# A change to a kernel

A Trainium2 kernel in raw Bass for eight cores. Each change is traced through the code before it is run; then its result is given, and at the end why.

## The inputs

From the reference program:

~~~python
D_MODEL = 1024
BATCH = 1
SEQ = 512
DEPTH = 1
GRID_W = 64
CTX_LEN = 256
N_HEADS = 8
QK_NOPE_DIM = 128
ROPE_DIM = 64
V_HEAD_DIM = 128
QK_HEAD_DIM = QK_NOPE_DIM + ROPE_DIM
Q_LORA_RANK = 256
KV_LORA_RANK = 128
ROPE_BASE = 10000.0
ATTN_SCALE = QK_HEAD_DIM ** -0.5
Q_BLOCK = 128
POOL_WINDOWS = (2, 4, 8, 16)
POOL_GROUPS = 4
POOL_WIDTH = D_MODEL
POOL_GROUP_DIM = POOL_WIDTH // POOL_GROUPS
N_BRANCHES = 2
KV_IN = KV_LORA_RANK + ROPE_DIM
Q_OFF = KV_IN
POOL_OFF = Q_OFF + Q_LORA_RANK
GATE_OFF = POOL_OFF + POOL_WIDTH
IN_WIDTH = GATE_OFF + N_BRANCHES * D_MODEL
PEER_HEADS = 8
N_KEYS = 128
N_EXPERTS = N_KEYS * N_KEYS
PEER_QDIM = 256
PEER_HALF = PEER_QDIM // 2
PEER_TOPK = 16
TOKEN_CHUNK = 128
EPS = 1e-6
kernel_name = "hybrid_mla_pool_peer_dit_block"
_drawn_inputs = setup_inputs
def setup_inputs(seed: int = 0) -> dict:
    key = jax.random.key(seed)
    ks = jax.random.split(key, 22)
    f32 = jnp.float32
    def nrm(k, shape, scale):
        return jax.random.normal(k, shape, f32) * scale
    def gain(k, shape):
        return 1.0 + 0.1 * jax.random.normal(k, shape, f32)
    return {
        "x": nrm(ks[0], (BATCH, SEQ, D_MODEL), 1.0),
        "c": nrm(ks[1], (BATCH, D_MODEL), 1.0),
        "ctx": nrm(ks[2], (BATCH, CTX_LEN, D_MODEL), 1.0),
        "c_ctx": nrm(ks[3], (D_MODEL,), 1.0),
        "w_ada": nrm(ks[4], (DEPTH, D_MODEL, 6 * D_MODEL), 0.5 * D_MODEL ** -0.5),
        "b_ada": nrm(ks[5], (DEPTH, 6 * D_MODEL), 0.01),
        "g_mix_pre": gain(ks[6], (DEPTH, D_MODEL)),
        "g_mix_post": gain(ks[7], (DEPTH, D_MODEL)),
        "g_ffn_pre": gain(ks[8], (DEPTH, D_MODEL)),
        "g_ffn_post": gain(ks[9], (DEPTH, D_MODEL)),
        "w_in": nrm(ks[10], (DEPTH, D_MODEL, IN_WIDTH), D_MODEL ** -0.5),
        "g_q_lora": gain(ks[11], (DEPTH, Q_LORA_RANK)),
        "w_uq": nrm(ks[12], (DEPTH, Q_LORA_RANK, N_HEADS * QK_HEAD_DIM), Q_LORA_RANK ** -0.5),
        "g_kv_lora": gain(ks[13], (DEPTH, KV_LORA_RANK)),
        "w_ukv": nrm(ks[14], (DEPTH, KV_LORA_RANK, N_HEADS * (QK_NOPE_DIM + V_HEAD_DIM)), KV_LORA_RANK ** -0.5),
        "w_pool": nrm(ks[15], (DEPTH, POOL_GROUPS, POOL_GROUP_DIM, POOL_GROUP_DIM), POOL_GROUP_DIM ** -0.5),
        "pool_scale": gain(ks[16], (DEPTH, POOL_WIDTH)),
        "w_out": nrm(ks[17], (DEPTH, D_MODEL, D_MODEL), D_MODEL ** -0.5),
        "peer_wq": nrm(ks[18], (DEPTH, D_MODEL, PEER_HEADS * PEER_QDIM), D_MODEL ** -0.5),
        "peer_keys": nrm(ks[19], (DEPTH, 2, N_KEYS, PEER_HALF), PEER_HALF ** -0.5),
        "peer_u": nrm(ks[20], (DEPTH, N_EXPERTS, D_MODEL), D_MODEL ** -0.5),
        "peer_v": nrm(ks[21], (DEPTH, N_EXPERTS, D_MODEL), D_MODEL ** -0.5),
    }
def setup_inputs(seed=0):
    import zlib
    import numpy as np
    out = dict(_drawn_inputs(seed))
    spreads = {}
    factors = {'g_q_lora': 3.154}
    for name, (base, spread) in spreads.items():
        noise = np.random.default_rng([zlib.crc32(name.encode()), seed]).standard_normal(out[name].shape)
        drawn = base * np.exp(spread * noise) if base else spread * noise
        out[name] = __import__('jax').numpy.asarray(drawn.astype(out[name].dtype))
    for name, factor in factors.items():
        out[name] = (out[name] * factor).astype(out[name].dtype)
    return out
~~~

## The kernel

This version passes the check below. Parts that the changes do not touch are left out, as marked.

~~~python
import concourse.bass as bass
from concourse import mybir
from contextlib import ExitStack
F32 = mybir.dt.float32
U32 = mybir.dt.uint32
ALU = mybir.AluOpType
ACT = mybir.ActivationFunctionType
AX = mybir.AxisListType
CORES = 8
P = 128
D = 1024
KC = D // P
T = 512
C = 256
KEYS = T + C
KT = KEYS // P
LT = T // P
OWN = T // CORES
PAD = 8
SPAN = OWN + 2 * PAD
MINE = slice(PAD, PAD + OWN)
H = 8
LAT = 128
ROPE = 64
KV_W = LAT + ROPE
QDIM = 192
SCALE = float(QDIM) ** -0.5
WINDOWS = (2, 4, 8, 16)
PH = 8
HG = PH // 2
NK = 128
TOPK = 16
SLOTS = HG * TOPK
EPS = 1e-6
CHUNK = 2 * D
QUARTER = P // 4
LOWEST = -3.0e38
COLS = {"b_ada": 48, "g_mix_pre": KC, "g_mix_post": KC, "g_ffn_pre": KC, "g_ffn_post": KC,
        "g_q": 2, "g_kv": 1, "eps": 1, "quarter": 2}
COL_AT = {}
_n = 0
for _k, _w in COLS.items():
    COL_AT[_k] = _n
    _n += _w
NCOLS = _n
TABLES = {"rot_cos": LT * ROPE // 2, "rot_sin": LT * ROPE, "rot_q": 3 * ROPE // 2}
TAB_AT = {}
_n = 0
for _k, _w in TABLES.items():
    TAB_AT[_k] = _n
    _n += _w
NTAB = _n
SAME = {"iota": TOPK, "inv_count": len(WINDOWS) * OWN, "inside": SPAN}
SAME_AT = {}
_n = 0
for _k, _w in SAME.items():
    SAME_AT[_k] = _n
    _n += _w
NSAME = _n
NROWS = P + D // 2 + NSAME
_ORDER = ("ada_mix*8 w_lora w_gate*2 uq*2 ada_rows uk w_gate*2 ada_rows w_gate*2 ada_rows w_gate*2 ada_rows "
          "ada_rows w_poolx*2 ada_rows w_poolx*2 ada_rows uv w_pool ada_rows w_out*2 ada_rows w_out*2 ada_rows*3 wq*8 "
          "ada_rows*4")
def _stream():
    seen, stream = {}, []
    for item in _ORDER.split():
        name, _, n = item.partition("*")
        for _ in range(int(n or 1)):
            stream.append((name, seen.get(name, 0), "dve" if name == "ada_rows" else "pe"))
            seen[name] = seen.get(name, 0) + 1
    return stream
STREAM = _stream()
AT = {(n, i): at for at, (n, i, _) in enumerate(STREAM)}
X_BEFORE = [1, 2, 4, 6]
ROUTE_BEFORE = [0, 4, 16, 32]
AT_ONCE = SLOTS - 6
def _use_count(at):
    return sum(1 for _, _, e in STREAM[:at + 1] if e == STREAM[at][2])
class Steps:
    def __init__(self, eng, sem):
        self.eng, self.sem, self.n = eng, sem, 0
    def add(self, ins):
        ins.then_inc(self.sem, 1)
        self.n = self.n + 1
    def sync(self):
        self.eng.wait_ge(self.sem, self.n)
    def link(self, ins):
        self.add(ins)
        self.sync()
def build(nc, a, out):
    ctx = ExitStack()
    with ctx:
        arena_bytes = nc.sbuf_bytes_remaining // 64 * 64
        ctx.enter_context(nc.sbuf_tensor("arena", [P, arena_bytes // 4], F32))
        base = nc.sbuf_base - arena_bytes
        class Region:
            def __init__(self, at):
                self.at = at
            def __call__(self, name, shape, dt=F32):
                n = 4
                for s in shape[1:]:
                    n *= s
                n = (n + 31) // 32 * 32
                assert self.at + n <= arena_bytes, (name, self.at + n, arena_bytes)
                t = nc.alloc_sbuf_tensor_at(name, list(shape), dt, offset=base + self.at)
                self.at += n
                return t
        sb = Region(0)
        ident = sb("ident", [P, P])
        ones = sb("ones", [P, P])
        cols = sb("cols", [P, NCOLS])
        tab = sb("tab", [P, NTAB])
        same = sb("same", [P, NSAME])
        fold = sb("fold", [P, 2 * OWN])
        keys = sb("keys", [P, 2, NK])
        cond = sb("cond", [P, KC, 2])
        silu = sb("silu", [P, KC, QUARTER])
        scale_row = sb("scale_row", [P, D // 2])
        silu_row = sb("silu_row", [P, D])
        modc = sb("modc", [P, KC, 2, 2])
        a_mix = sb("a_mix", [P, KC, 2])
        modf_raw = sb("modf_raw", [P, 4 * KC])
        modf = sb("modf", [P, 4 * KC])
        gcol_mix = sb("gcol_mix", [P, KC])
# ... lines 125 to 150 left out
        EARLY = sb.at
        x_t = sb("x_t", [P, KC, KEYS])
        LATE_END = sb.at
        START = sb.at
        w_kv = sb("w_kv", [P, KC, KV_W])
        w_kva = sb("w_kva", [P, KC, 2, KV_W])
        START_END = sb.at
# ... lines 158 to 184 left out
        RING_AT = sb.at
# ... lines 186 to 238 left out
        RING = (arena_bytes - RING_AT) // (4 * CHUNK)
        ring = [sb(f"ring{b}", [P, CHUNK]) for b in range(RING)]
        ps = ctx.enter_context(nc.psum_tensor("ps", [P, 8, 512], F32))
        def bank(n, w=512):
            return ps[:, n, 0:w]
        def banks2(n, w):
            return ps[:, n:n + 2, :].rearrange("p a b -> p (a b)")[:, 0:w]
        def tiles(n, w=OWN):
            return ps[:, n, 0:KC * w].rearrange("p (k t) -> p k t", t=w)
        def col(name, n=0):
            return cols[:, COL_AT[name] + n:COL_AT[name] + n + 1]
        def colv(name):
            return cols[:, COL_AT[name]:COL_AT[name] + COLS[name]]
        def table(name):
            return tab[:, TAB_AT[name]:TAB_AT[name] + TABLES[name]]
        def alike(name):
            return same[:, SAME_AT[name]:SAME_AT[name] + SAME[name]]
        def chunk(name, i, parts):
            w = a[name].shape[2]
            return ring[AT[name, i] % RING][:, 0:w].rearrange("p (a b) -> p a b", a=parts)
        def sem(name):
            return ctx.enter_context(nc.semaphore(name))
# ... lines 261 to 266 left out
        rows_in = [sem(f"rows_in{b}") for b in range(RING)]
        pe_used, dve_used, v_used = sem("pe_used"), sem("dve_used"), sem("v_used")
        dve_step, act_step, pool_step = sem("dve_step"), sem("act_step"), sem("pool_step")
        ones_ready, silu_ready, silu_row_done = map(
            sem, ("ones_ready", "silu_ready", "silu_row_done"))
        silu_spread, silu_row_ready = sem("silu_spread"), sem("silu_row_ready")
        sq_ready, sq_added, x_std_ready, xn_ready = map(sem, ("sq_ready", "sq_added", "x_std_ready", "xn_ready"))
        x_rs_ready = sem("x_rs_ready")
# ... lines 275 to 310 left out
        NCH = len(STREAM)
        def wait_free(eng, at):
            before = at - RING
            if before < 0:
                return
            if before >= NCH:
                eng.wait_ge(v_used, before - NCH + 1)
            else:
                eng.wait_ge(pe_used if STREAM[before][2] == "pe" else dve_used, _use_count(before))
        def wait_chunk(eng, name, i):
            at = AT[name, i]
            eng.wait_ge(ring_in[at % RING], 16 * (at // RING + 1))
        def wait_used(eng, name, i):
            eng.wait_ge(pe_used, _use_count(AT[name, i]))
        block = ctx.enter_context(nc.Block())
        @block.sync
        def _(sp):
            for at, (name, i, _) in enumerate(STREAM):
                if at == 1:
                    sp.dma_start(w_kv[:, :, :], a["w_kv"]).then_inc(kv_w_in, 16)
                if at in X_BEFORE:
                    b = X_BEFORE.index(at)
                    sp.dma_start(x_t[:, 2 * b:2 * b + 2, :].rearrange("p k t -> p (k t)"), a["x_t"][b]).then_inc(x_in[b], 16)
                wait_free(sp, at)
# ... lines 335 to 395 left out
        def _(act):
            step = Steps(act, act_step)
            f = nc.scalar.activation
            act.dma_start(cond[:, :, :], a["cond"]).then_inc(cond_in, 16)
            act.dma_start(same_rows[0:2, :], a["rows"]).then_inc(rows_loaded, 16)
            act.dma_start(cols[:, :], a["cols"]).then_inc(cols_in, 16)
            act.wait_ge(ones_ready, 1)
# ... lines 403 to 407 left out
            def square(k):
                act.wait_ge(x_in[k // 2], 16)
                if k >= 2:
                    act.wait_ge(sq_added, max(k - 1, 2))
                f(sq_x[k % 2][:, :], x_t[:, k, :], ACT.Square).then_inc(sq_ready, 1)
            def mod_copy(k):
                wait_used(act, "ada_mix", k)
                if k >= 2:
                    act.wait_ge(mod_done, k - 1)
                f(mod_row[k % 2][:, :], bank(5 + k % 2, 2 * P), ACT.Copy).then_inc(mod_rows_ready, 1)
            def modulate(k):
                act.wait_ge(xn_ready, 1)
                act.wait_ge(a_mix_ready, k + 1)
                f(h_own[:, k, :], h_own[:, k, :], ACT.Identity, scale=a_mix[:, k, 0:1],
                  bias=modc[:, k, 0, 0:1]).then_inc(h_ready, 1)
# ... lines 423 to 426 left out
            for k in range(KC):
                mod_copy(k)
                if k == 2:
                    act.dma_start(tab[:, :], a["tab"]).then_inc(table_in, 16)
                    act.dma_start(keys[:, :, :], a["keys"]).then_inc(keys_in, 16)
                if k + 1 in X_BEFORE:
                    b = X_BEFORE.index(k + 1)
                    square(2 * b)
                    square(2 * b + 1)
# ... lines 436 to 441 left out
            for at in (0, QUARTER):
                f(shift_kv[at:at + 1, 0:LAT], ps[at:at + 1, 2, 2 * KV_W:2 * KV_W + LAT], ACT.Copy).then_inc(shift_kv_ready, 1)
                f(shift_kv[at:at + 1, LAT:], ps[at:at + 1, 3, 2 * KV_W:2 * KV_W + ROPE], ACT.Copy).then_inc(shift_kv_ready, 1)
            wait_used(act, "w_lora", 0)
            f(cq_tok[:, :], bank(0, P), ACT.Copy).then_inc(cq_tok_ready, 1)
            act.wait_ge(cq_turned, 1)
            f(cq_sq[:, :, :], bank(1, 2 * OWN).rearrange("p (a t) -> p a t", t=OWN), ACT.Square).then_inc(cq_sq_ready, 1)
            for t in range(KT):
                act.wait_ge(kv_copied, t // 2 + 1)
                step.add(f(prob[0][:, t * LAT:(t + 1) * LAT], kv_sb[:, t, 0:LAT], ACT.Square, accum_out=kv_ss[:, t:t + 1]))
            act.wait_ge(cq_sum_done, 1)
            f(tok_std[:, :], bank(7, OWN), ACT.Sqrt, scale=0.5 / P, bias=col("eps")).then_inc(cq_std_ready, 1)
# ... lines 454 to 456 left out
            f(ckv_t[:, :], banks2(2, KEYS), ACT.Copy).then_inc(ckv_t_ready, 1)
            wait_used(act, "uq", 1)
            f(qn_tok[:, :], bank(0), ACT.Copy).then_inc(qn_tok_ready, 1)
            act.wait_ge(q_heads_turned, 1)
            f(qn[:, :], bank(2), ACT.Copy).then_inc(qn_ready, 1)
            def prob_exp(qt):
                act.wait_ge(max_ready, qt + 1)
                f(prob[qt][:, :], banks2(2 * (qt % 2), KEYS), ACT.Exp, bias=nmax[:, qt:qt + 1],
                  accum_out=rsum[:, qt:qt + 1]).then_inc(exp_ready, 1)
            def pt_copy(qt):
                act.wait_ge(pt_turned, qt + 1)
                f(p_t[:, :, qt * P:(qt + 1) * P], banks2(4, KEYS).rearrange("p (k q) -> p k q", q=P),
                  ACT.Copy).then_inc(pt_even, 1)
# ... lines 470 to 475 left out
            for n in range(2):
                wait_used(act, "w_gate", 4 * n + 3)
                f(gates[:, n, :], bank(6 + n), ACT.Sigmoid).then_inc(gates_ready, 1)
            wait_used(act, "w_poolx", 3)
            f(pool_tok[:, :], bank(6), ACT.Copy).then_inc(pool_tok_ready, 1)
            act.wait_ge(pool_turned, 1)
            f(pooled[:, :, :], tiles(7), ACT.Copy).then_inc(pooled_ready, 1)
            act.wait_ge(mrg_turned, 1)
            f(mrg[:, :, :], tiles(3), ACT.Copy).then_inc(mrg_ready, 1)
            wait_used(act, "w_out", 3)
            f(y_tok[:, :], bank(4), ACT.Copy).then_inc(y_tok_ready, 1)
            act.wait_ge(y_turned, 1)
# ... lines 488 to 494 left out
            def route_copies(hg):
                wait_used(act, "wq", 2 * hg + 1)
                f(q_tok[hg % 2][:, :, :], bank(2 + hg % 2, 2 * P).rearrange("p (a t) -> p a t", t=P),
                  ACT.Copy).then_inc(q_tok_ready, 1)
                act.wait_ge(q_turned, hg + 1)
                f(q_t[hg % 2][:, :, :], bank(4 + hg % 2, 2 * P).rearrange("p (a t) -> p a t", t=P),
                  ACT.Copy).then_inc(q_t_ready, 1)
                act.wait_ge(sc_done, hg + 1)
                f(s_sb[hg][:, :, :], bank(6 + hg % 2, 2 * NK).rearrange("p (a n) -> p a n", n=NK),
                  ACT.Copy).then_inc(sc_copied, 1)
            def gate_e(hg):
                act.wait_ge(logits_ready, hg + 1)
                f(gate[:, hg, :], gate[:, hg, :], ACT.Exp, accum_out=gsum[:, hg:hg + 1]).then_inc(gate_exp, 1)
            route_copies(0)
            act.wait_ge(hf_turned, 1)
            f(hf_tok[:, :], banks2(0, D), ACT.Copy).then_inc(hf_tok_ready, 1)
            route_copies(1)
            route_copies(2)
            route_copies(3)
            for s in range(SLOTS):
                if s in ROUTE_BEFORE:
                    gate_e(ROUTE_BEFORE.index(s))
                act.wait_ge(dot_ready, s + 1)
                f(gel[:, s:s + 1], dot[:, s:s + 1], ACT.Gelu).then_inc(gelu_ready, 1)
                if s == SLOTS - 8:
                    act.wait_ge(final_rows_done, 1)
                    f(x_mid_tok[:, :], bank(4), ACT.Copy).then_inc(final_rows_ready, 1)
                    f(gcol_row[:, :], bank(5), ACT.Copy).then_inc(final_rows_ready, 1)
            f(spare[:, 2:3], col("eps"), ACT.Sqrt)
            act.wait_ge(v_used, SLOTS)
            f(y_sq.rearrange("p k t -> p (k t)"), bank(2), ACT.Square, accum_out=o_ss[:, :]).then_inc(o_sq_ready, 1)
            act.wait_ge(o_sum_done, 1)
            f(o_std[:, :], bank(3, 1), ACT.Sqrt, scale=1.0 / D, bias=col("eps")).then_inc(o_std_ready, 1)
        @block.vector
        def _(dve):
            step = Steps(dve, dve_step)
            v = nc.vector
            bada = colv("b_ada")
            def per_token(t):
                return t.unsqueeze(1).to_broadcast([P, KC, OWN])
            def per_feature(t):
                return t.unsqueeze(2).to_broadcast([P, KC, OWN])
            dve.wait_ge(silu_ready, 1)
            v.tensor_copy(silu_bc[:, :, :], silu[:, :, 0:1].to_broadcast([P, KC, P])).then_inc(silu_spread, 1)
            dve.wait_ge(ident_ready, 1)
            for n in range(2):
                v.tensor_tensor(fold[:, n * OWN:(n + 1) * OWN], ident[:, 0:OWN], ident[:, OWN:2 * OWN],
                                ALU.add).then_inc(fold_ready, 1)
            dve.wait_ge(silu_row_done, 1)
            v.tensor_copy(silu_row[:, :], banks2(2, D)).then_inc(silu_row_ready, 1)
            def add_squares(k):
                dve.wait_ge(sq_ready, k + 1)
                if k == 1:
                    v.tensor_tensor(sq_all[:, :], sq_x[0][:, :], sq_x[1][:, :], ALU.add).then_inc(sq_added, 2)
                else:
                    dve.wait_ge(sq_added, k)
                    v.tensor_tensor(sq_all[:, :], sq_all[:, :], sq_x[k % 2][:, :], ALU.add).then_inc(sq_added, 1)
            dve.wait_ge(cols_in, 16)
            for k in range(KC):
                dve.wait_ge(mod_done, k + 1)
                both = bada[:, 0:2 * KC].rearrange("p (w k) -> p w k", w=2)[:, :, k:k + 1].to_broadcast([P, 2, 2])
                v.tensor_tensor(modc[:, k, :, :], ps[:, 7, 0:4].rearrange("p (w s) -> p w s", w=2),
                                both, ALU.add).then_inc(mod_copied, 1)
                dve.wait_ge(mod_copied, k + 1)
                v.tensor_scalar(a_mix[:, k, :], modc[:, k, 1, :], 1.0, col("g_mix_pre", k),
                                ALU.add, ALU.mult).then_inc(a_mix_ready, 1)
                dve.wait_ge(a_mix_ready, k + 1)
                dve.wait_ge(kv_w_in, 16)
                for s in range(2):
                    v.tensor_scalar(w_kva[:, k, s, :], w_kv[:, k, :], a_mix[:, k, s:s + 1], None,
                                    ALU.mult).then_inc(w_kva_ready, 1)
                if k + 1 in X_BEFORE:
                    b = X_BEFORE.index(k + 1)
                    if b:
                        add_squares(2 * b)
                    add_squares(2 * b + 1)
                if k == KC - 2:
                    dve.wait_ge(x_std_ready, 1)
                    step.link(v.reciprocal(own_rs[:, :], x_std[:, 0:SPAN]))
                    v.tensor_tensor(h_own[:, :, :], x_t[:, :, 0:SPAN], own_rs[:, :].unsqueeze(1).to_broadcast([P, KC, SPAN]),
                                    ALU.mult).then_inc(xn_ready, 1)
            dve.wait_ge(x_std_turned, 1)
            v.reciprocal(x_rs[:, :], ps[:, 1, C:C + KT]).then_inc(x_rs_ready, 1)
            step.link(v.tensor_scalar(gq_scaled[:, :], colv("g_q"), SCALE, None, ALU.mult))
            def mod_rows(i):
                if i == 0:
                    dve.wait_ge(silu_row_ready, 1)
                wait_chunk(dve, "ada_rows", i)
                rows = chunk("ada_rows", i, 2)
                for n in range(2):
                    m = 2 * i + n
                    ins = v.scalar_tensor_tensor(out=rows[:, n, :], in0=rows[:, n, :], scalar=1.0, in1=silu_row[:, :],
                                                 op0=ALU.mult, op1=ALU.mult, accum_out=modf_raw[:, m:m + 1])
                    if n == 0:
                        step.add(ins)
                    else:
                        ins.then_inc(dve_used, 1)
            def mod_vector(n):
                dve.wait_ge(dve_used, 4 * n + 4)
                step.sync()
                at = slice(n * KC, (n + 1) * KC)
                step.link(v.tensor_tensor(modf[:, at], modf_raw[:, at], bada[:, (2 + n) * KC:(3 + n) * KC], ALU.add))
                return modf[:, at]
            dve.wait_ge(x_rs_ready, 1)
            dve.wait_ge(kv_done, 1)
            for n in range(KT // 2):
                v.tensor_tensor(kv_sb[:, 2 * n:2 * n + 2, :], bank(2 + n, 2 * KV_W).rearrange("p (a w) -> p a w", w=KV_W),
                                x_rs[:, 2 * n:2 * n + 2].unsqueeze(2).to_broadcast([P, 2, KV_W]),
                                ALU.mult).then_inc(kv_copied, 1)
            dve.wait_ge(kv_copied, KT // 2)
            dve.wait_ge(table_in, 16)
            cos = table("rot_cos").rearrange("p (t a f) -> p t a f", a=2, f=ROPE // 4)
            sin = table("rot_sin").rearrange("p (t r) -> p t r", r=ROPE)
            def pairs(t):
                return t.rearrange("p t (a h f) -> p t a h f", a=2, h=2)
            for half in range(2):
                step.add(v.tensor_tensor(pairs(rot_a[:, :, :])[:, :, :, half, :],
                                         pairs(kv_sb[:, 0:LT, LAT:])[:, :, :, half, :], cos, ALU.mult))
            for half in range(2):
                step.add(v.tensor_tensor(pairs(rot_b[:, :, :])[:, :, :, half, :],
                                         pairs(kv_sb[:, 0:LT, LAT:])[:, :, :, 1 - half, :],
                                         pairs(sin)[:, :, :, half, :], ALU.mult))
            dve.wait_ge(kv_std_ready, 1)
            step.link(v.reciprocal(kv_rs[:, :], kv_std[:, :]))
            v.tensor_tensor(ckvn[:, :, :], kv_sb[:, :, 0:LAT], kv_rs[:, :].unsqueeze(2).to_broadcast([P, KT, LAT]),
                            ALU.mult).then_inc(ckvn_ready, 1)
            dve.wait_ge(cq_std_ready, 1)
            step.link(v.reciprocal(tok_rs[:, :], tok_std[:, :]))
            for k in range(2):
                v.scalar_tensor_tensor(out=cqn[:, k, :], in0=ps[:, 1, k * OWN:(k + 1) * OWN], scalar=gq_scaled[:, k:k + 1],
                                       in1=tok_rs[:, :], op0=ALU.mult, op1=ALU.mult).then_inc(cqn_ready, 1)
            for twin in range(2):
                v.tensor_tensor(krd[:, 0:LT, twin, :], rot_a[:, :, :], rot_b[:, :, :], ALU.add).then_inc(kr_ready, 1)
                v.tensor_copy(krd[:, LT:, twin, :], kv_sb[:, LT:, LAT:]).then_inc(kr_ready, 1)
            dve.wait_ge(kr_turned, 1)
            v.tensor_copy(kr_t[:, :], banks2(4, KEYS)).then_inc(kr_t_ready, 1)
            mod_rows(0)
            wait_used(dve, "uq", 1)
            raw = bank(1, H // 2 * ROPE).rearrange("p (h r) -> p h r", r=ROPE)
            cos = (table("rot_q")[:, 0:ROPE // 2].rearrange("p (a f) -> p a f", a=2).unsqueeze(1)
                   .to_broadcast([P, H // 2, 2, ROPE // 4]))
            sin = table("rot_q")[:, ROPE // 2:].unsqueeze(1).to_broadcast([P, H // 2, ROPE])
            for half in range(2):
                step.add(v.tensor_tensor(pairs(qr_swap[:, :, :])[:, :, :, half, :], pairs(raw)[:, :, :, 1 - half, :],
                                         pairs(sin)[:, :, :, half, :], ALU.mult))
            for half in range(2):
                step.add(v.tensor_tensor(pairs(qr_tok[:, :, :])[:, :, :, half, :], pairs(raw)[:, :, :, half, :], cos, ALU.mult))
            step.sync()
            v.tensor_tensor(qr_tok[:, :, :], qr_tok[:, :, :], qr_swap[:, :, :], ALU.add).then_inc(qr_tok_ready, 1)
            dve.wait_ge(q_heads_turned, 2)
            v.tensor_copy(qr[:, :, :], bank(3, 2 * P).rearrange("p (a q) -> p a q", q=P)).then_inc(qr_ready, 1)
            wait_used(dve, "uk", 0)
            v.tensor_scalar(q_lat[:, :], bank(0), col("g_kv"), None, ALU.mult).then_inc(q_lat_ready, 1)
            def row_max(qt):
                dve.wait_ge(s_done, qt // 2 + 1)
                v.tensor_reduce(nmax[:, qt:qt + 1], banks2(2 * (qt % 2), KEYS), AX.X, ALU.max,
                                negate=True).then_inc(max_ready, 1)
            def norm_rows(qt):
                dve.wait_ge(exp_ready, qt + 1)
                step.link(v.reciprocal(rinv[:, qt:qt + 1], rsum[:, qt:qt + 1]))
                v.tensor_scalar(prob[qt][:, :], prob[qt][:, :], rinv[:, qt:qt + 1], None, ALU.mult).then_inc(prob_ready, 1)
            def pt_copy(qt):
                dve.wait_ge(pt_turned, qt + 1)
                v.tensor_copy(p_t[:, :, qt * P:(qt + 1) * P],
                              banks2(4, KEYS).rearrange("p (k q) -> p k q", q=P)).then_inc(pt_odd, 1)
            row_max(0)
            row_max(1)
            norm_rows(0)
            norm_rows(1)
            mod_rows(1)
            pt_copy(1)
            row_max(2)
            row_max(3)
            norm_rows(2)
            norm_rows(3)
            mod_rows(2)
            pt_copy(3)
            mod_rows(3)
            dve.wait_ge(o_lat_done, 1)
            v.tensor_scalar(o_lat[:, :], bank(0), col("g_kv"), None, ALU.mult).then_inc(o_lat_ready, 1)
            for i in range(4, 7):
                mod_rows(i)
            gt_m = mod_vector(0)
            step.link(v.tensor_tensor(gcol_mix[:, :], gt_m, colv("g_mix_post"), ALU.mult))
            dve.wait_ge(gates_ready, 2)
            wait_used(dve, "uv", 0)
            step.add(v.tensor_tensor(attn_g[:, :], bank(1), gates[:, 0, :], ALU.mult))
            wait_used(dve, "w_pool", 0)
            dve.wait_ge(gp_ready, 1)
            step.link(v.tensor_tensor(pool_g[:, :], bank(2), gates[:, 1, :], ALU.mult))
            v.tensor_tensor(mrg_tok[:, :], attn_g[:, :], pool_g[:, :], ALU.add).then_inc(mrg_tok_ready, 1)
            mod_rows(7)
            mod_rows(8)
            mod_rows(9)
            dve.wait_ge(y_std_ready, 1)
            step.link(v.reciprocal(tok_rs[:, :], tok_std[:, :]))
            step.link(v.tensor_tensor(y_n[:, :, :], tiles(5), per_token(tok_rs[:, :]), ALU.mult))
            step.link(v.tensor_tensor(y_n[:, :, :], y_n[:, :, :], per_feature(gcol_mix[:, :]), ALU.mult))
            v.tensor_tensor(x_mid[:, :, :], x_own[:, :, :], y_n[:, :, :], ALU.add).then_inc(x_mid_ready, 1)
            dve.wait_ge(xm_sq_ready, 1)
            v.tensor_reduce(xm_part[:, :], y_sq.rearrange("p k t -> p t k"), AX.X, ALU.add).then_inc(xm_part_ready, 1)
            for i in range(10, 12):
                mod_rows(i)
            dve.wait_ge(xm_std_ready, 1)
            step.link(v.reciprocal(tok_rs[:, :], tok_std[:, :]))
            step.link(v.tensor_tensor(y_n[:, :, :], x_mid[:, :, :], per_token(tok_rs[:, :]), ALU.mult))
            sh_f = mod_vector(1)
            sc_f = mod_vector(2)
            step.link(v.scalar_tensor_tensor(out=a_ffn[:, :], in0=sc_f, scalar=1.0, in1=colv("g_ffn_pre"),
                                             op0=ALU.add, op1=ALU.mult))
            step.link(v.tensor_tensor(y_n[:, :, :], y_n[:, :, :], per_feature(a_ffn[:, :]), ALU.mult))
            for twin in range(2):
                v.tensor_tensor(hfd[:, :, twin, :], y_n[:, :, :], per_feature(sh_f), ALU.add).then_inc(hf_ready, 1)
            dve.wait_ge(rows_copied, 1)
            dve.wait_ge(fold_ready, 2)
            def expert_ids(hg, first):
                at = slice(first, first + 8)
                step.add(v.tensor_scalar(pos_half[:, 0, at], pos[:, at], 4, None, ALU.logical_shift_right))
                step.add(v.tensor_scalar(pos_half[:, 1, at], pos[:, at], TOPK - 1, None, ALU.bitwise_and))
                step.sync()
                for p in range(2):
                    step.add(v.tensor_tensor(pick[:, p, at, :], pos_half[:, p, at].unsqueeze(2).to_broadcast([P, 8, TOPK]),
                                             alike("iota").unsqueeze(1).to_broadcast([P, 8, TOPK]), ALU.is_equal))
                step.sync()
                for p in range(2):
                    step.add(v.tensor_tensor(pick[:, p, at, :], pick[:, p, at, :],
# ... lines 721 to 757 left out
            def gate_norm(hg):
                dve.wait_ge(gate_exp, hg + 1)
                step.link(v.reciprocal(grec[:, hg:hg + 1], gsum[:, hg:hg + 1]))
                step.link(v.tensor_scalar(gate[:, hg, :], gate[:, hg, :], grec[:, hg:hg + 1], None, ALU.mult))
            def expert_dot(s):
                dve.wait_ge(rows_in[s % RING], 16 * (s // RING + 1))
                u = ring[(NCH + s) % RING][:, 0:D]
                v.scalar_tensor_tensor(out=u, in0=u, scalar=1.0, in1=hf_tok[:, :], op0=ALU.mult, op1=ALU.mult,
                                       accum_out=dot[:, s:s + 1]).then_inc(dot_ready, 1)
            def expert_weight(s):
                dve.wait_ge(gelu_ready, s + 1)
                if s >= 4:
                    dve.wait_ge(v_used, s - 3)
                v.tensor_scalar(diag[s % 4][:, :], fold[:, 0:OWN], gel[:, s:s + 1], gate[:, s // TOPK, s % TOPK:s % TOPK + 1],
                                ALU.mult, ALU.mult).then_inc(diag_ready, 1)
            for s in range(SLOTS):
                if s in ROUTE_BEFORE:
                    hg = ROUTE_BEFORE.index(s)
                    route(hg)
                    if hg == 0:
                        for i in range(12, 16):
                            mod_rows(i)
                        gt_f = mod_vector(3)
                        v.tensor_tensor(gcol_ffn[:, :], gt_f, colv("g_ffn_post"), ALU.mult).then_inc(gcol_ready, 1)
# ... lines 782 to 803 left out
        def _(pe):
            mm = nc.tensor.matmul
            def products(dst, weights, moving, n=KC):
                for k in range(n):
                    ins = mm(dst, weights(k), moving(k), start=(k == 0), stop=(k == n - 1))
                return ins
            def token_sums(dst, sq):
                return products(dst, lambda k: ones[:, :], lambda k: sq[:, k, :])
            def square_totals():
                pe.wait_ge(sq_added, KC)
                mm(bank(0), ones[:, :], sq_all[:, 0:T], start=True, stop=True)
                mm(bank(1, C), ones[:, :], sq_all[:, T:KEYS], start=True, stop=True).then_inc(x_sum_done, 1)
            def turn_x_std():
                pe.wait_ge(x_std_ready, 1)
                for t in range(KT):
                    ins = mm(ps[:, 1, C + t:C + t + 1], x_std[0:1, t * P:(t + 1) * P], ones[0:1, 0:1], start=True, stop=True)
                ins.then_inc(x_std_turned, 1)
            def mix_mod(k):
                wait_chunk(pe, "ada_mix", k)
                if k >= 2:
                    pe.wait_ge(mod_rows_ready, k - 1)
                w = chunk("ada_mix", k, KC)
                for j in range(KC):
                    q = slice((j % 4) * QUARTER, (j % 4 + 1) * QUARTER)
                    ins = mm(ps[q, 5 + k % 2, 0:2 * P], silu[:, j, :], w[:, j, :], start=(j < 4), stop=(j >= 4),
                             tile_position=(0, q.start))
                ins.then_inc(pe_used, 1)
            def mix_mod_turn(k):
                pe.wait_ge(mod_rows_ready, k + 1)
                if k >= 1:
                    pe.wait_ge(mod_copied, k)
                for n in range(2):
                    ins = mm(ps[:, 7, 2 * n:2 * n + 2], mod_row[k % 2][:, n * P:(n + 1) * P], colv("quarter"),
                             start=True, stop=True)
                ins.then_inc(mod_done, 1)
            def kv_product(k):
                pe.wait_ge(w_kva_ready, 2 * k + 2)
                for t in range(KT):
                    mm(ps[:, 2 + t // 2, (t % 2) * KV_W:(t % 2 + 1) * KV_W], x_t[:, k, t * P:(t + 1) * P],
                       w_kva[:, k, int(t >= LT), :], start=(k == 0 and t % 2 == 0), stop=False, skip_group_check=True)
                for s, at in enumerate((0, QUARTER)):
                    for bank_n, w in ((2, slice(0, LAT)), (3, slice(LAT, KV_W))):
                        ins = mm(ps[at:at + 1, bank_n, 2 * KV_W:2 * KV_W + w.stop - w.start], modc[:, k, 0, s:s + 1],
                                 w_kv[:, k, w], start=False, stop=False, skip_group_check=True, tile_position=(0, at))
                return ins
            def kv_shift():
                pe.wait_ge(shift_kv_ready, 4)
                for t in range(KT):
                    at = 0 if t < LT else QUARTER
                    ins = mm(ps[:, 2 + t // 2, (t % 2) * KV_W:(t % 2 + 1) * KV_W], x_std[at:at + 1, t * P:(t + 1) * P],
                             shift_kv[at:at + 1, :], start=False, stop=True, skip_group_check=True, tile_position=(at, 0))
                return ins
# ... lines 856 to 867 left out
            for k in range(KC):
# ... lines 869 to 873 left out
                if k == 1:
                    pe.wait_ge(silu_row_ready, 1)
                if k >= 1:
                    if k % 2:
# ... lines 878 to 881 left out
            def project(name, i, bank_n, at, tokens):
                wait_chunk(pe, name, i)
                w = chunk(name, i, KC)
                for k in range(KC):
                    for half in range(2):
                        ins = mm(ps[half * OWN:(half + 1) * OWN, bank_n, at:at + P], tokens(k), w[:, k, half * P:(half + 1) * P],
                                 start=(k == 0), stop=(k == KC - 1), tile_position=(0, half * OWN))
                ins.then_inc(pe_used, 1)
            def turn_tiles(dst, src, n):
                for i in range(n):
                    ins = nc.tensor.transpose(dst[:, i * P:(i + 1) * P], src[:, i * P:(i + 1) * P], ident[:, :])
                return ins
            def own(k):
                return h_own[:, k, MINE]
            def pool_tiles(i):
                pe.wait_ge(h_pool_ready, i + 1)
                project("w_poolx", i, 6, i * P, lambda k: h_pool[:, i, k, :])
            def gate_tiles(i):
                project("w_gate", i, 6 + i // 4, (i % 4) * P, own)
            pe.wait_ge(h_ready, KC)
            project("w_lora", 0, 0, 0, own)
            kv_shift().then_inc(kv_done, 1)
            pe.wait_ge(cq_tok_ready, 1)
            pe.wait_ge(x_rs_ready, 1)
            turn_tiles(bank(1, P), cq_tok, 1).then_inc(cq_turned, 1)
            gate_tiles(0)
            pe.wait_ge(cq_sq_ready, 1)
            products(bank(7, OWN), lambda k: ones[:, :], lambda k: cq_sq[:, k, :], 2).then_inc(cq_sum_done, 1)
            gate_tiles(1)
            pe.wait_ge(ckvn_ready, 1)
            for t in range(KT):
                ins = nc.tensor.transpose(banks2(2, KEYS)[:, t * P:(t + 1) * P], ckvn[:, t, :], ident[:, :])
            ins.then_inc(ckv_turned, 1)
            pe.wait_ge(kr_ready, 4)
            for t in range(KT):
                ins = nc.tensor.transpose(banks2(4, KEYS)[:, t * P:(t + 1) * P],
                                          krd[:, t, :, :].rearrange("p a r -> p (a r)"), ident[:, :])
            ins.then_inc(kr_turned, 1)
            pe.wait_ge(cqn_ready, 2)
            wait_chunk(pe, "uq", 0)
            wait_chunk(pe, "uq", 1)
            w_half = H // 2 * QDIM
            for b, ws in ((0, slice(0, H // 2 * P)), (1, slice(H // 2 * P, w_half))):
                for k in range(2):
                    for half in range(2):
                        ins = mm(ps[half * OWN:(half + 1) * OWN, b, 0:ws.stop - ws.start], cqn[:, k, :],
                                 chunk("uq", k, 1)[:, 0, half * w_half + ws.start:half * w_half + ws.stop],
                                 start=(k == 0), stop=(k == 1), tile_position=(0, half * OWN))
                    if b == 1:
                        ins.then_inc(pe_used, 1)
            pe.wait_ge(qn_tok_ready, 1)
            pe.wait_ge(ckv_t_ready, 1)
            turn_tiles(bank(2), qn_tok, 4).then_inc(q_heads_turned, 1)
            pe.wait_ge(qr_tok_ready, 1)
            turn_tiles(bank(3), qr_tok.rearrange("p h r -> p (h r)"), 2).then_inc(q_heads_turned, 1)
            pe.wait_ge(qn_ready, 1)
            wait_chunk(pe, "uk", 0)
            for m in range(H):
                hs = slice(m * OWN, (m + 1) * OWN)
                ins = mm(ps[:, 0, hs], chunk("uk", 0, H)[:, m // 2 + m % 2 * (H // 2), :], qn[:, hs], start=True, stop=True)
            ins.then_inc(pe_used, 1)
            def scores(first):
                both = (first, first + 1)
                if first:
                    pe.wait_ge(exp_ready, first)
                def parts(qt):
                    return [(bank(2 * (qt % 2) + b, ks.stop - ks.start), ks) for b, ks in ((0, slice(0, T)), (1, slice(T, KEYS)))]
                for qt in both:
                    for dst, ks in parts(qt):
                        mm(dst, q_lat[:, qt * P:(qt + 1) * P], ckv_t[:, ks], start=True, stop=False)
                for b in range(2):
                    for qt in both:
                        dst, ks = parts(qt)[b]
                        rot = slice(qt % 2 * ROPE, (qt % 2 + 1) * ROPE)
                        ins = mm(dst, qr[rot, qt // 2, :], kr_t[rot, ks], start=False, stop=True, tile_position=(rot.start, 0))
                ins.then_inc(s_done, 1)
            def turn(qt):
                pe.wait_ge(prob_ready, qt + 1)
                if qt >= 1:
                    pe.wait_ge(pt_odd if qt % 2 == 0 else pt_even, (qt + 1) // 2)
                for t in range(KT):
                    ins = nc.tensor.transpose(banks2(4, KEYS)[:, t * P:(t + 1) * P], prob[qt][:, t * P:(t + 1) * P], ident[:, :])
                ins.then_inc(pt_turned, 1)
            pe.wait_ge(q_lat_ready, 1)
            pe.wait_ge(qr_ready, 1)
            pe.wait_ge(ckv_t_ready, 1)
            pe.wait_ge(kr_t_ready, 1)
            scores(0)
            gate_tiles(2)
            gate_tiles(3)
            turn(0)
            scores(2)
            turn(1)
            gate_tiles(4)
            turn(2)
            gate_tiles(5)
            turn(3)
            gate_tiles(6)
            gate_tiles(7)
            pe.wait_ge(pt_even, 2)
            pe.wait_ge(pt_odd, 2)
            products(bank(0), lambda t: ckvn[:, t, :], lambda t: p_t[:, t, :], KT).then_inc(o_lat_done, 1)
            pe.wait_ge(gates_ready, 1)
            for i in range(4):
                pool_tiles(i)
            pe.wait_ge(gates_ready, 2)
            pe.wait_ge(pool_tok_ready, 1)
            turn_tiles(bank(7), pool_tok, 4).then_inc(pool_turned, 1)
            pe.wait_ge(o_lat_ready, 1)
            wait_chunk(pe, "uv", 0)
            for h in range(H):
                half, m = h % 2, 2 * (h % (H // 2)) + h // (H // 2)
                ins = mm(ps[half * OWN:(half + 1) * OWN, 1, (h // 2) * P:(h // 2 + 1) * P], o_lat[:, m * OWN:(m + 1) * OWN],
                         chunk("uv", 0, H)[:, h, :], start=True, stop=True, tile_position=(0, half * OWN))
            ins.then_inc(pe_used, 1)
            pe.wait_ge(pooled_ready, 1)
            wait_chunk(pe, "w_pool", 0)
            w = chunk("w_pool", 0, 2 * len(WINDOWS))
            for g in range(len(WINDOWS)):
                for k in range(2):
                    for half in range(2):
                        ins = mm(ps[half * OWN:(half + 1) * OWN, 2, g * P:(g + 1) * P], pooled[:, 2 * g + k, :],
                                 w[:, 2 * g + k, half * P:(half + 1) * P], start=(k == 0), stop=(k == 1),
                                 tile_position=(0, half * OWN))
            ins.then_inc(pe_used, 1)
            pe.wait_ge(mrg_tok_ready, 1)
            turn_tiles(bank(3), mrg_tok, 4).then_inc(mrg_turned, 1)
            pe.wait_ge(mrg_ready, 1)
            for i in range(4):
                project("w_out", i, 4, i * P, lambda k: mrg[:, k, :])
            pe.wait_ge(y_tok_ready, 1)
            turn_tiles(bank(5), y_tok, 4).then_inc(y_turned, 1)
            pe.wait_ge(y_sq_ready, 1)
# ... lines 1015 to 1019 left out
            for hg in range(HG):
                if hg >= 2:
                    pe.wait_ge(q_tok_ready, hg - 1)
                for p in range(2):
                    project("wq", 2 * hg + p, 2 + hg % 2, p * P, lambda k: hfd[:, k, 0, :])
                pe.wait_ge(q_tok_ready, hg + 1)
                if hg >= 2:
# ... lines 1027 to 1040 left out
            for s in range(SLOTS):
                pe.wait_ge(diag_ready, s + 1)
                if s == SLOTS - 1:
                    pe.wait_ge(v_last_in, 16)
                rows = ring[(NCH + s) % RING][:, D:2 * D]
                for half in range(2):
                    ins = mm(ps[half * OWN:(half + 1) * OWN, 2, :], diag[s % 4][:, :], rows[:, half * D // 2:(half + 1) * D // 2],
                             start=(s == 0), stop=(s == SLOTS - 1), tile_position=(0, half * OWN))
                ins.then_inc(v_used, 1)
# ... lines 1050 to 1061 left out
def _order(core):
    import numpy as np
    lo, hi = core * OWN - PAD, (core + 1) * OWN + PAD
    span = [t % T for t in range(lo, hi)]
    rest = [t for t in range(T) if t not in set(span)]
    inside = np.array([0 <= t < T for t in range(lo, hi)], np.float32)
    return np.array(span + rest), inside
def _tables(core):
# ... lines 1070 to 1080 left out
    tabs = {
        "rot_cos": cos.reshape(LT, P, ROPE // 2).transpose(1, 0, 2).reshape(P, -1),
        "rot_sin": sin.reshape(LT, P, ROPE).transpose(1, 0, 2).reshape(P, -1),
        "rot_q": np.tile(np.concatenate([cos[MINE], sin[MINE]], axis=1), (2, 1)),
# ... lines 1085 to 1088 left out
def _layout(x, c, ctx, c_ctx, w_ada, b_ada, g_mix_pre, g_mix_post, g_ffn_pre, g_ffn_post, w_in, g_q_lora, w_uq,
            g_kv_lora, w_ukv, w_pool, pool_scale, w_out, peer_wq, peer_keys, peer_u, peer_v):
    import numpy as np
    def chunks(w):
        n = w.shape[1] // 256
        return w.reshape(KC, P, n, 256).transpose(2, 1, 0, 3).reshape(n, P, KC * 256)
    def vec(t):
        return t.reshape(-1, P).T
    win = w_in[0]
    q_off, pool_off, gate_off = KV_W, KV_W + 256, KV_W + 256 + D
    uq = w_uq[0].reshape(2, P, 2, H // 2, QDIM)
    uq = np.concatenate([uq[..., :P].reshape(2, P, 2, -1), uq[..., P:].reshape(2, P, 2, -1)], axis=-1)
    ukv = w_ukv[0].reshape(LAT, H, 2 * P)
    cols = np.concatenate([vec(b_ada[0]), vec(g_mix_pre[0]), vec(g_mix_post[0]), vec(g_ffn_pre[0]), vec(g_ffn_post[0]),
# ... lines 1103 to 1105 left out
    shared = {
# ... lines 1107 to 1109 left out
        "w_kv": win[:, 0:KV_W].reshape(KC, P, KV_W).transpose(1, 0, 2),
        "ada_mix": w_ada[0][:, 0:2 * D].reshape(KC, P, 2, KC, P).transpose(3, 1, 0, 2, 4).reshape(KC, P, CHUNK),
        "ada_rows": w_ada[0][:, 2 * D:].T.reshape(16, 2, P, D).transpose(0, 2, 1, 3).reshape(16, P, CHUNK),
        "w_lora": chunks(win[:, q_off:pool_off]),
        "w_poolx": chunks(win[:, pool_off:gate_off]),
        "w_gate": chunks(win[:, gate_off:]),
        "uq": uq.reshape(2, P, H * QDIM),
        "uk": ukv[:, :, 0:P].transpose(2, 1, 0).reshape(1, P, H * LAT),
        "uv": ukv[:, :, P:].reshape(1, P, H * P),
        "w_pool": w_pool[0].reshape(4, 2, P, 2 * P).transpose(2, 0, 1, 3).reshape(1, P, CHUNK),
        "w_out": chunks(w_out[0]),
        "wq": chunks(peer_wq[0].reshape(D, 2, HG, 2, P).transpose(0, 2, 3, 1, 4).reshape(D, -1)),
        "experts": np.concatenate([peer_u[0], peer_v[0]], axis=1),
    }
# ... lines 1124 to 1127 left out
    for core in range(CORES):
# ... lines 1129 to 1131 left out
        own.append({"x_t": np.ascontiguousarray(tokens.reshape(KEYS, 4, 2, P).transpose(1, 3, 2, 0).reshape(4, P, 2 * KEYS)),
                    "tab": tab,
                    "rows": np.concatenate([halves, scale, np.stack([alike, np.zeros_like(alike)])], axis=1)})
    return shared, own
def kernel(**inputs):
# ... lines 1137 to 1144 left out
    for name, w in maps[0].items():
        aps[name[3:]] = nc.dram_tensor(name, w.shape, _mybir.dt.from_np(w.dtype), kind="ExternalInput").ap()
    out = nc.dram_tensor("out_0", (P, D // 2), _mybir.dt.float32, kind="ExternalOutput").ap()
# ... lines 1148 to 1152 left out
~~~

## The check

Each version is built for the chip and then run in the instruction-level simulator with its race detector on. The run must end, and the outputs must be finite and agree with the reference within bounds. A version can fail by a data race, a semaphore race, a deadlock, NaN or inf, wrong values, a read of memory that it has not written, or a refusal by the build. The simulator fills memory that was never written with NaN and refuses most reads of bytes that still belong to an earlier tile.

## Change 1, to the kernel above

~~~diff
--- before.py
+++ after.py
@@ -58,8 +58,8 @@
     _n += _w
 NSAME = _n
 NROWS = P + D // 2 + NSAME
-_ORDER = ("ada_mix*8 w_lora w_gate*2 uq*2 ada_rows uk w_gate*2 ada_rows w_gate*2 ada_rows w_gate*2 ada_rows "
-          "ada_rows w_poolx*2 ada_rows w_poolx*2 ada_rows uv w_pool ada_rows w_out*2 ada_rows w_out*2 ada_rows*3 wq*8 "
+_ORDER = ("ada_mix*6 ada_rows ada_mix*2 ada_rows*2 w_lora ada_rows w_gate*2 uq*2 w_gate uk w_gate ada_rows w_gate*2 ada_rows "
+          "w_gate*2 ada_rows w_poolx*4 uv w_pool ada_rows w_out*2 ada_rows w_out*2 ada_rows*3 wq*8 "
           "ada_rows*4")
 def _stream():
     seen, stream = {}, []
@@ -71,7 +71,7 @@
     return stream
 STREAM = _stream()
 AT = {(n, i): at for at, (n, i, _) in enumerate(STREAM)}
-X_BEFORE = [1, 2, 4, 6]
+X_BEFORE = [1, 2, 4, 5]
 ROUTE_BEFORE = [0, 4, 16, 32]
 AT_ONCE = SLOTS - 6
 def _use_count(at):
@@ -549,6 +549,19 @@
                 else:
                     dve.wait_ge(sq_added, k)
                     v.tensor_tensor(sq_all[:, :], sq_all[:, :], sq_x[k % 2][:, :], ALU.add).then_inc(sq_added, 1)
+            def mod_rows(i):
+                if i == 0:
+                    dve.wait_ge(silu_row_ready, 1)
+                wait_chunk(dve, "ada_rows", i)
+                rows = chunk("ada_rows", i, 2)
+                for n in range(2):
+                    m = 2 * i + n
+                    ins = v.scalar_tensor_tensor(out=rows[:, n, :], in0=rows[:, n, :], scalar=1.0, in1=silu_row[:, :],
+                                                 op0=ALU.mult, op1=ALU.mult, accum_out=modf_raw[:, m:m + 1])
+                    if n == 0:
+                        step.add(ins)
+                    else:
+                        ins.then_inc(dve_used, 1)
             dve.wait_ge(cols_in, 16)
             for k in range(KC):
                 dve.wait_ge(mod_done, k + 1)
@@ -573,22 +586,12 @@
                     step.link(v.reciprocal(own_rs[:, :], x_std[:, 0:SPAN]))
                     v.tensor_tensor(h_own[:, :, :], x_t[:, :, 0:SPAN], own_rs[:, :].unsqueeze(1).to_broadcast([P, KC, SPAN]),
                                     ALU.mult).then_inc(xn_ready, 1)
+                if k >= KC - 3:
+                    mod_rows(k - KC + 3)
             dve.wait_ge(x_std_turned, 1)
             v.reciprocal(x_rs[:, :], ps[:, 1, C:C + KT]).then_inc(x_rs_ready, 1)
             step.link(v.tensor_scalar(gq_scaled[:, :], colv("g_q"), SCALE, None, ALU.mult))
-            def mod_rows(i):
-                if i == 0:
-                    dve.wait_ge(silu_row_ready, 1)
-                wait_chunk(dve, "ada_rows", i)
-                rows = chunk("ada_rows", i, 2)
-                for n in range(2):
-                    m = 2 * i + n
-                    ins = v.scalar_tensor_tensor(out=rows[:, n, :], in0=rows[:, n, :], scalar=1.0, in1=silu_row[:, :],
-                                                 op0=ALU.mult, op1=ALU.mult, accum_out=modf_raw[:, m:m + 1])
-                    if n == 0:
-                        step.add(ins)
-                    else:
-                        ins.then_inc(dve_used, 1)
+            mod_rows(3)
             def mod_vector(n):
                 dve.wait_ge(dve_used, 4 * n + 4)
                 step.sync()
@@ -628,7 +631,6 @@
                 v.tensor_copy(krd[:, LT:, twin, :], kv_sb[:, LT:, LAT:]).then_inc(kr_ready, 1)
             dve.wait_ge(kr_turned, 1)
             v.tensor_copy(kr_t[:, :], banks2(4, KEYS)).then_inc(kr_t_ready, 1)
-            mod_rows(0)
             wait_used(dve, "uq", 1)
             raw = bank(1, H // 2 * ROPE).rearrange("p (h r) -> p h r", r=ROPE)
             cos = (table("rot_q")[:, 0:ROPE // 2].rearrange("p (a f) -> p a f", a=2).unsqueeze(1)
@@ -661,19 +663,17 @@
             row_max(1)
             norm_rows(0)
             norm_rows(1)
-            mod_rows(1)
+            mod_rows(4)
             pt_copy(1)
             row_max(2)
             row_max(3)
             norm_rows(2)
             norm_rows(3)
-            mod_rows(2)
+            mod_rows(5)
             pt_copy(3)
-            mod_rows(3)
+            mod_rows(6)
             dve.wait_ge(o_lat_done, 1)
             v.tensor_scalar(o_lat[:, :], bank(0), col("g_kv"), None, ALU.mult).then_inc(o_lat_ready, 1)
-            for i in range(4, 7):
-                mod_rows(i)
             gt_m = mod_vector(0)
             step.link(v.tensor_tensor(gcol_mix[:, :], gt_m, colv("g_mix_post"), ALU.mult))
             dve.wait_ge(gates_ready, 2)
@@ -932,6 +932,7 @@
             pe.wait_ge(qn_tok_ready, 1)
             pe.wait_ge(ckv_t_ready, 1)
             turn_tiles(bank(2), qn_tok, 4).then_inc(q_heads_turned, 1)
+            gate_tiles(2)
             pe.wait_ge(qr_tok_ready, 1)
             turn_tiles(bank(3), qr_tok.rearrange("p h r -> p (h r)"), 2).then_inc(q_heads_turned, 1)
             pe.wait_ge(qn_ready, 1)
@@ -967,7 +968,6 @@
             pe.wait_ge(ckv_t_ready, 1)
             pe.wait_ge(kr_t_ready, 1)
             scores(0)
-            gate_tiles(2)
             gate_tiles(3)
             turn(0)
             scores(2)
~~~

### Trace

1. Hunks in order.
 - `_ORDER`: the weight stream is re-sorted. This changes `STREAM`, `AT`, ring slots, and `ring_in`, `pe_used`, `dve_used` counts.
 - `X_BEFORE`: the last entry goes from 6 to 5. It places the DMA of `x_t` part 3 and also the `square`/`add_squares` calls.
 - Vector: `mod_rows` is defined before the k loop, and `if k >= KC - 3` calls `mod_rows(k - KC + 3)`.
 - Vector: the old definition goes, and `mod_rows(3)` follows the `gq_scaled` link.
 - Vector: the call `mod_rows(0)` after `kr_t` goes. The attention calls become 4, 5, 6, and `range(4, 7)` goes.
 - PE: `gate_tiles(2)` (bank 6, columns 256..383) moves from after `scores(0)` to before the `qr_tok` transposes.

2. Are all chunks still present? New positions: ada_mix0-5 at 0-5, rows0 6, ada_mix6-7 at 7-8, rows1-2 at 9-10, w_lora 11, rows3 12, gate0-1 13-14, uq 15-16, gate2 17, uk 18, gate3 19, rows4 20, gate4-5 21-22, rows5 23, gate6-7 24-25, rows6 26, w_poolx 27-30, uv 31, w_pool 32, rows7 33, w_out0-1 34-35, rows8 36, w_out2-3 37-38, rows9-11 39-41, wq 42-49, rows12-15 50-53. That makes 54 chunks: 16 rows, 8 gates. The old string also sums to 54 with uv at 31, so from uv on the positions are equal and `(NCH + s) % RING` is unchanged.

3. `_use_count` counts only entries of the same engine, so each engine must consume in stream order. PE runs ada_mix0..7, w_lora, gate0, gate1, uq0, uq1, then the moved gate2, uk, `scores(0)`, gate3, gate4, gate5, gate6, gate7, w_poolx, uv, w_pool, w_out, wq. That is the stream's PE subsequence exactly, the swap of gate2 and uk included. Examples: `wait_used(act, "ada_mix", 7)` gives 8, w_lora 9, uq1 13, gate2 14, uk 15, gate3 16. `wait_used(dve, "uk", 0)` therefore waits for 15, after uk's last product. The counts match.

4. DVE order: k=5 gives rows 0, k=6 rows 1, k=7 rows 2, then 3; attention 4, 5, 6; then 7, 8, 9; 10, 11; 12..15. Each index occurs once and ascends. `mod_vector(0)` waits `dve_used` >= 4, covering rows 0-3, which fill `modf_raw` columns 0..7; `step.sync()` covers the n=0 halves. `mod_vector(1)` needs 8, `mod_vector(2)` 12, after rows 11, and `mod_vector(3)` 16. All are issued before their wait.

5. Can the early `mod_rows(0)` read something unwritten? It reads `silu_row`, copied before the loop from `banks2(2, D)` with `silu_row_ready`, and `if i == 0: dve.wait_ge(silu_row_ready, 1)` comes first. It reads ring slot 6 % RING after `wait_chunk`. `modf_raw` is allocated before `EARLY` and has its own bytes there. `rows` lies in that chunk's slot. Both SBUF inputs start at partition 0.

6. Slot reuse: `ring_in` is per slot, and the next DMA in a slot waits for `pe_used` or `dve_used` of the previous occupant, which itself came after that occupant's load. Example: the chunk at 6 + RING waits `dve_used` >= 1, raised by the n=1 half. The n=0 half is earlier on the same DVE; the Trainium skill calls that queue strict FIFO and says a following op does not start until the pipe has emptied. No two loads of one slot are in flight together.

7. Does a stall cycle arise between the sync queue, PE and DVE? RING depends on omitted allocations. Take 7 as a small example. Rows0 (6) needs no free wait. Rows1 (9) needs chunk 2 used, rows2 (10) chunk 3, rows3 (12) chunk 5: all ada_mix, used without these rows. Gate0 (13) needs rows0, used at DVE k=5. Uq1 (16) needs rows1, gate2 (17) rows2, gate3 (19) rows3; all four rows are issued before DVE's kv scaling, so no later PE result is needed for them.

8. Attention, same RING. Rows4 (20) needs chunk 13, used before uq. DVE reaches it after `norm_rows(1)`, which needs `scores(0)`, before PE's gate3. PE `turn(2)` waits `pt_odd` 1, given after rows4; nothing in rows4 waits on `turn(2)`. Rows5 (23) needs chunk 16, done. `turn(3)` needs only `prob_ready` 4 and `pt_even` 2, and `pt_copy(3)` follows rows5. Gates 6 and 7 (24, 25) need 17 and 18. Rows6 (26) needs 19, gate3, done. w_poolx3 (30) needs rows5; uv (31) waits `o_lat_ready`, behind rows6, which needs no uv. A larger RING relaxes every line. No cycle.

9. Squares with `X_BEFORE = [1, 2, 4, 5]`: calls fall at k=0, 1, 3, 4. At ACT k=4, `square(6)` waits `sq_added` >= 5, reached by `add_squares(4)` at DVE k=3. `square(7)` waits 6, reached by `add_squares(5)`, also k=3. DVE k=4 then waits `sq_ready` 7 and 8. ACT's k=3 squares need `sq_added` 3 and 4: `add_squares(2)` and `(3)`, from DVE k=1. ACT issues `mod_copy(4)` ahead of its squares, so PE can produce `mod_done` 5. The totals reach KC = 8 at DVE k=4, one trip earlier than `pe.wait_ge(sq_added, KC)` used to see.

10. DMA side: part 3 is issued before chunk 5, into its own `x_t` range with its own `x_in[3]`. `square(k)` waits `x_in[k // 2]`. PE `kv_product(6)` reads that part. The lines around its call are left out, but w_kva for k=6 is ready only after DVE k=4, where `add_squares(6)` has seen `sq_ready` 7, itself after `x_in[3]`. That read is ordered.

11. Could DVE's waits inside the k loop block `x_std_ready`? At k=5, w_kva_ready 12 is raised before rows0, and rows0 waits only for `silu_row_ready`, from DVE's own copy before the loop, and for a load. At k=6 `xn_ready` is raised before rows1. At k=7 rows2 precedes `x_std_turned`, which PE gives from `x_std_ready`. The call sites of `square_totals` and the ACT Sqrt are in omitted, unchanged lines; their inputs now arrive no later in DVE's program order.

12. `step` accounting: rows0 adds one to `dve_step` before the `own_rs` link at k=6, whose `sync` then waits for both. The counter is kept in issue order at build time, and the printed increments come from DVE alone.

13. Moved `gate_tiles(2)`: does bank 6 collide? ACT read bank 6 last in `mod_copy(7)`, covered by `mod_rows_ready` 8 before the last `mix_mod_turn`. Its next reader is the Sigmoid after `wait_used(act, "w_gate", 3)` = 16. Around the move ACT reads banks 0 and 2, DVE bank 1. The halves write different quadrants, and each group opens and closes before the next group on that quadrant, so `start` clearing bits of bank 6 harms no open sum. Gate0 and gate1 data stay, since only bits are cleared.

14. The `qr_tok` transposes into bank 3 keep their `ckv_t_ready` and `qr_tok_ready` waits. `q_heads_turned` still rises 1 then 2 on PE. `own(k)` reads `h_own`, covered by `h_ready` KC; the later `kv`, `uq` and attention writes printed do not touch it.

15. Weighing: no fault follows from the printed lines. The riskiest new access is the DVE read and in-place write of rows chunks inside the modulation loop; `wait_chunk`, `silu_row_ready` and the `dve_used` wait in `wait_free` close it. Residual doubt lies in the omitted allocations and the omitted parts of the k loops. The forecast is that the version should pass.

Verdict before the run: it passes the check (chance of passing: 85 in 100).

### Result

The version passed the check. It also gave the right result on a Trainium2 chip.

## Why change 1 passed

A near version failed with a data race:

~~~text
RaceCondition: Single-core race (core 0)
WRITE(ring6_174) without proper synchronization with prior op READ(ring6_174) which is PE instruction #278, but this WRITE is only synchronized with PE instructions through #275. The current op is SDMA packets on HWDGE queue of SP (qSPDynamicHW) engines 0,1,2,3,4,5,6,7,8,9,10,11,12,13,14,15 (#33 on engine 0).
Prior Instruction I-2084 :  PE Matmult wait:S[ring_in6]>=32 out=[dt.float32@ps_set:[[4096, 128], [1, 64]]] in=[dt.float32@qn_123_set:[[512, 128], [1, 64]], dt.float32@ring6_174_set:[[2048, 128], [1, 128]]] start_tensor_calc=True stop_tensor_calc=True tile_size=(128, 128) tile_position=(0, 0) 
[cut]
~~~

From that version to this one:

~~~diff
--- before.py
+++ after.py
@@ -59,5 +59,5 @@
 NSAME = _n
 NROWS = P + D // 2 + NSAME
-_ORDER = ("ada_mix*6 ada_rows ada_mix*2 ada_rows*2 w_lora ada_rows w_gate*2 uq*2 uk w_gate*2 ada_rows w_gate*2 ada_rows "
+_ORDER = ("ada_mix*6 ada_rows ada_mix*2 ada_rows*2 w_lora ada_rows w_gate*2 uq*2 w_gate uk w_gate ada_rows w_gate*2 ada_rows "
           "w_gate*2 ada_rows w_poolx*4 uv w_pool ada_rows w_out*2 ada_rows w_out*2 ada_rows*3 wq*8 "
           "ada_rows*4")
@@ -933,6 +933,6 @@
             pe.wait_ge(ckv_t_ready, 1)
             turn_tiles(bank(2), qn_tok, 4).then_inc(q_heads_turned, 1)
+            gate_tiles(2)
             pe.wait_ge(qr_tok_ready, 1)
-            gate_tiles(2)
             turn_tiles(bank(3), qr_tok.rearrange("p h r -> p (h r)"), 2).then_inc(q_heads_turned, 1)
             pe.wait_ge(qn_ready, 1)
~~~

`pe_used` is one running count. `_use_count(at)` gives the target from the order in `STREAM`, so the PE must finish chunks in exactly that order. The easiest break was moving `gate_tiles(2)` ahead of `uk`. Here `_ORDER` reads `uq*2 w_gate uk w_gate`: gate2 is chunk 17 with count 14, and `uk` is chunk 18 with count 15. The PE raises 14 after gate2 and 15 after `uk`.

In the near version `_ORDER` reads `uq*2 uk w_gate*2`, while the PE still ran gate2 first. There `uk` is chunk 17 with count 14, which the PE reached at gate2's end. The message fits: the PE read takes `qn` and `ring6` and waits for `ring_in6` >= 32, so 17 % RING is 6 and 17 // RING is 1, and RING is 11. The next load of that slot is chunk 28, for which `wait_free` asks only for `pe_used` >= 14. That is met before the `uk` products have read the slot. The message says the same: the write is synchronized with the PE only through #275, while the read is #278.

The order rule comes from the code and the race from the message. The other difference, `gate_tiles(2)` before or after the `qr_tok_ready` wait, leaves the chunk order unchanged. The pass rests on the matching order and on ascending `mod_rows` calls on the vector engine.

The trace in hindsight. The forecast was right. Step 3 decided it: it listed the PE order, named the gate2 and `uk` swap, and gave 14 for gate2, 15 for `uk` and 16 for gate3, all of which recount correctly. Step 4 does the same for the rows.

Step 6 leaned on the pipe-emptying statement, to which the Trainium skill adds that an op that is not held starts earlier; the run raised no race there. Step 7 took RING as 7 as an example, because the allocations are left out; the near message gives 11, which only relaxes the waits. Steps 10 and 11 touched left-out loop lines, and the pass settles those doubts for this build. Step 15 ranked the early rows accesses as riskiest, though the near fault lay in the order of step 3.

To carry over. When a consumer of streamed chunks moves and a shared counter releases the slots by stream position, list the engine's real order of consumption beside the stream and recompute the count at each swapped chunk. A swap on one side only can let a slot be refilled before it is read.
